# A change to a kernel

A Trainium2 kernel in raw Bass. Each change is traced through the code before it is run; then its result is given, and at the end why.

## The inputs

From the reference program:

~~~python
D_MODEL = 1024
BATCH = 1
SEQ = 1024
DEPTH = 1
DEC_BATCH = 8
DEC_SEQ = 1
PAST_LEN = 4096
PAGE_SIZE = 128
N_GROUPS = 4
W_GRP = D_MODEL // N_GROUPS
HEAD_DIM = 64
H_A = W_GRP // HEAD_DIM
H_C = W_GRP // HEAD_DIM
H_M = 4
HEAD_DIM_M = W_GRP // H_M
G_B = 4
GB_DIM = W_GRP // G_B
CHUNK = 128
QBLK = 128
C_PAIRS = ((128, 1), (512, 4), (2048, 16))
C_WIN = 2048
N_MEM = 256
N_BUCKETS = 32
MAX_DIST = 2048
CONV_W = 3
D_FF = ((8 * D_MODEL // 3 + 127) // 128) * 128
FORGET_BIAS_MEAN = 2.0
EPS = 1e-6
NEG = -1e30
PROJ_WIDTHS = (W_GRP, W_GRP, W_GRP, H_A, W_GRP, W_GRP, W_GRP, W_GRP, W_GRP, W_GRP)
D_IN = sum(PROJ_WIDTHS)
kernel_name = 'hybrid_fox_sgu_dilated_mem_decoder_step'
_drawn_inputs = setup_inputs
def setup_inputs(seed: int = 0) -> dict:
    key = jax.random.key(seed)
    ks = iter(jax.random.split(key, 40))
    def nrm(shape, scale=1.0):
        return scale * jax.random.normal(next(ks), shape, jnp.float32)
    n_pages = PAST_LEN // PAGE_SIZE
    n_used = DEC_BATCH * n_pages
    n_pool = n_used + (n_used + 3) // 4
    cw = min(C_WIN, PAST_LEN)
    page_table = jax.random.permutation(next(ks), n_pool)[:n_used].reshape(DEC_BATCH, n_pages).astype(jnp.int32)
    return {
        'x_prompt': nrm((BATCH, SEQ, D_MODEL)),
        'x_sample': nrm((DEC_BATCH, DEC_SEQ, D_MODEL)),
        'mem_prompt': nrm((BATCH, N_MEM, D_MODEL)),
        'cache_a_k': nrm((DEPTH, n_pool, PAGE_SIZE, H_A, HEAD_DIM)),
        'cache_a_v': nrm((DEPTH, n_pool, PAGE_SIZE, H_A, HEAD_DIM)),
        'cache_a_logf': jax.nn.log_sigmoid(FORGET_BIAS_MEAN + nrm((DEPTH, n_pool, PAGE_SIZE, H_A))),
        'cache_c_k': nrm((DEPTH, DEC_BATCH, cw, H_C, HEAD_DIM)),
        'cache_c_v': nrm((DEPTH, DEC_BATCH, cw, H_C, HEAD_DIM)),
        'cache_mem_k': nrm((DEPTH, DEC_BATCH, N_MEM, H_M, HEAD_DIM_M)),
        'cache_mem_v': nrm((DEPTH, DEC_BATCH, N_MEM, H_M, HEAD_DIM_M)),
        'state_ffn_conv': nrm((DEPTH, DEC_BATCH, CONV_W - 1, 2 * D_FF)),
        'page_table': page_table,
        'norm_mix': 1.0 + nrm((DEPTH, D_MODEL), 0.02),
        'w_in': nrm((DEPTH, D_MODEL, D_IN), D_MODEL ** -0.5),
        'b_forget': FORGET_BIAS_MEAN + nrm((DEPTH, H_A), 0.5),
        'qk_gain': 1.0 + nrm((DEPTH, 6, HEAD_DIM), 0.02),
        'w_spatial': nrm((DEPTH, G_B, CHUNK, CHUNK), CHUNK ** -0.5),
        'b_spatial': 1.0 + nrm((DEPTH, G_B, CHUNK), 0.1),
        'rel_bias': nrm((N_BUCKETS, H_C), 0.1),
        'norm_mem': 1.0 + nrm((DEPTH, D_MODEL), 0.02),
        'w_mem_kv': nrm((DEPTH, D_MODEL, 2 * W_GRP), D_MODEL ** -0.5),
        'norm_out': 1.0 + nrm((DEPTH, D_MODEL), 0.02),
        'w_out': nrm((DEPTH, D_MODEL, D_MODEL), D_MODEL ** -0.5),
        'norm_ffn': 1.0 + nrm((DEPTH, D_MODEL), 0.02),
        'w_up': nrm((DEPTH, D_MODEL, 2 * D_FF), D_MODEL ** -0.5),
        'conv_w': nrm((DEPTH, CONV_W, 2 * D_FF), CONV_W ** -0.5),
        'conv_b': nrm((DEPTH, 2 * D_FF), 0.02),
        'w_down': nrm((DEPTH, D_FF, D_MODEL), D_FF ** -0.5),
    }
def setup_inputs(seed=0):
    import zlib
    import numpy as np
    out = dict(_drawn_inputs(seed))
    spreads = {}
    factors = {'norm_mix': 2.825,
     'norm_mem': 2.837,
     'norm_out': 3.573,
     'norm_ffn': 2.936,
     'conv_b': 5.106}
    for name, (base, spread) in spreads.items():
        noise = np.random.default_rng([zlib.crc32(name.encode()), seed]).standard_normal(out[name].shape)
        drawn = base * np.exp(spread * noise) if base else spread * noise
        out[name] = jnp.asarray(drawn.astype(out[name].dtype))
    for name, factor in factors.items():
        out[name] = (out[name] * factor).astype(out[name].dtype)
    return out
~~~

## The kernel

This version passes the check below. Parts that the changes do not touch are left out, as marked.

~~~python
import math
import numpy as np
import concourse.bass as bass
from concourse import mybir
from concourse.alu_op_type import AluOpType as ALU
from contextlib import ExitStack
P = 128
DM, SEQ, NSAMP, NMEM = 1024, 1024, 8, 256
COLS = NSAMP + SEQ
KC = DM // P
NT = SEQ // P
WG, HD, NH = 256, 64, 4
# ... lines 13 to 15 left out
PAGES, PSZ, NPOOL = 32, 128, 320
# ... lines 17 to 22 left out
ATT, DIL, MEMG = 0, 1, 2
NSET = 12
# ... lines 25 to 71 left out
def build(nc, t):
# ... lines 73 to 77 left out
    with ctx:
# ... lines 79 to 113 left out
        qst0 = at("qst0", [P, NT, P], f32, u10_0)[0]
        kst0 = at("kst0", [P, NT, P], f32, 224416)[0]
        qhl, o = at("qhl", [P, 2, SEQ], f32r, o); khh, o = at("khh", [P, 2, SEQ], f32r, o)
        q1c, o = at("q1c", [P, 2, SEQ], f32r, o); klc, o = at("klc", [HD + 2, 2, SEQ], f32r, o)
# ... lines 118 to 129 left out
        crow, o = at("crow", [4 * NT, 3, P], f32r, o)
# ... lines 131 to 139 left out
        oN, o2 = at("oN", [P, NT, DM], f32, o2)
        att0 = o2
        vst, o2 = at("vst", [P, 2, NT, 2, HD + 1], f32, o2)
        toeC, o2 = at("toeC", [P, 2, SEQ], f32, o2)
        nm, o2 = at("nm", [P, 2, 3], f32, o2)
        rc, o2 = at("rc", [P, 2, 2], f32, o2)
# ... lines 146 to 152 left out
        mkd, o2 = at("mkd", [P, NSET, WG], f32, o2)
        lg0 = o2
        lg, o2 = at("lg", [P, 2, SEQ], f32, o2)
        pts, o2 = at("pts", [P, 2, NT, P], f32, o2)
# ... lines 157 to 195 left out
        ps = ctx.enter_context(nc.psum_tensor("ps", [P, 8, 512], f32))
# ... lines 197 to 215 left out
        scr_c = dram("scr_c", (8, 2, SEQ))
        sems = {}
        def S(name):
            if name not in sems:
                sems[name] = ctx.enter_context(nc.semaphore(name))
            return sems[name]
        units = [(5, 0), (5, 1)] + [(b, tt) for b in range(5) for tt in ["S"] + list(range(NT))]
        UI = {k: i for i, k in enumerate(units)}
# ... lines 224 to 228 left out
        bank = {k: (6 if k[1] == "S" else prompt_no[k] % 4) for k in units}
# ... lines 230 to 233 left out
        NI = {k: i for i, k in enumerate(norm_units)}
        dve_units = [k for k in units if k[0] in NORM or k[0] == 1]
        DI = {k: i for i, k in enumerate(dve_units)}
# ... lines 237 to 262 left out
        def chunk_turns():
            turns = {u: [] for u in range(-1, NU)}
            for b in range(1, 5):
                for kc in range(KC):
                    turns[UI[(b - 1, kc if kc < 4 else 7)]].append(POS[b] * KC + kc)
# ... lines 268 to 271 left out
        NKP = 48
        k_room = {u: 0.0 for u in range(NU)}
        for u_, (b_, t_) in enumerate(units):
# ... lines 275 to 279 left out
        for u_ in range(NU):
            acc_ += k_room[u_]
            while n_ < NKP and acc_ * NKP >= (n_ + 1) * sum(k_room.values()) * 0.999:
                K_AT[u_].append(n_)
                n_ += 1
        assert n_ == NKP
        K_ASK = {u: [n + 4 for n in K_AT.get(u - 1, ()) if n + 4 < NKP] for u in range(NU)}
        NKA = NSAMP * PAGES // 4
# ... lines 288 to 291 left out
        def load_pages(sp, pool, seq, group, slot, pages=range(4), dst=ring, sem="ring_ld"):
# ... lines 293 to 306 left out
        NCM = len(cm)
# ... lines 308 to 316 left out
        HEADS = [(ATT, hh) for hh in range(NH)] + [(MEMG, 0), (MEMG, 2)] + [(DIL, hh) for hh in range(NH)]
        PAIR = [0, 0, 1, 1, 2, 3, 4, 4, 5, 5]
        PAIR_GROUP = [ATT, ATT, MEMG, MEMG, DIL, DIL]
        STEPS = len(HEADS) * NT
        DORD = [4, 5, 6, 7, 0, 1, 2, 3]
# ... lines 322 to 331 stand in the diff
            return qtile(g) + 1 if two(g // NT) else 4
        def qtile(g):
            H, s = divmod(g, NT)
            return s if not two(H) else ALTERNATE[s] if H + 1 < len(HEADS) else NT - 1 - s
        big_to = [0]
# ... lines 337 to 343 stand in the diff
        V0, V1, V2 = 12, 26, 42
        M0, C0 = 4 * NT, 6 * NT
        v_step = [4 + k for k in range(V0)] + [16 + (k - V0) * 16 // (V1 - V0) for k in range(V0, V1)] + \
            [M0 + (k - V1) * 16 // (V2 - V1) for k in range(V1, V2)] + [C0 + (k - V2) * 23 // (NV - V2) for k in range(V2, NV)]
        V_AT = {}
        for k_, g_ in enumerate(v_step):
            V_AT.setdefault(g_, []).append(k_)
        def vset(k):
            if k < NVA:
                return k // 8, k % 8 == 0, k % 8 == 7
            i = k - NVA
            ends = (3, 6, 8, 10)
            n = next(x for x in range(4) if i < ends[x])
            return 8 + n, i in (0, 3, 6, 8), i + 1 == ends[n]
        def v_total(k):
            return sum(32 if n < NVA else 16 for n in range(k % 4, k + 1, 4))
        def v_total_sp(k):
            return sum(32 for n in range(k % 4, min(k + 1, NVA), 4))
        def k_total(n):
            return 64 * (n // 4 + 1) if n < NKA else 64 * (NKA // 4) + 16 * ((n - NKA) // 4 + 1)
        V_PAIR = {}
        for k_ in range(NVA):
            V_PAIR.setdefault(max(v_step[k_ - 4], 3) if k_ >= 4 else 0, []).append(k_)
        SET_END = {}
# ... lines 368 to 374 stand in the diff
            sp.dma_start(prm_a[:, :], t["prm"][:, 0:PR["gain"][1]]).then_inc(S("prm_ld"), 16)
            def w_load(q):
                b, kc = divmod(q, KC)
# ... lines 378 to 399 left out
            def outputs(k):
# ... lines 401 to 414 left out
                for i, d in enumerate(dst):
                    sp.dma_start(d[r, :], z[:, i * WG:(i + 1) * WG]).then_inc(so, 16)
            def pair(x, hp):
                return x[:, hp * P:(hp + 1) * P].rearrange("(t p) c -> p t c", p=P)
            def qk_load(hp):
                grp, par = PAIR_GROUP[hp], hp % 2
                nk = 2 if grp == MEMG else NT
                qd, kd = (qst0, kst0) if hp == 0 else (qst[:, par], kst[:, par])
                sp.dma_start(qd[:, :, :], pair(scr_q[grp], hp % 2)).then_inc(S(f"qk_ld{par}"), 16)
                sp.dma_start(kd[:, 0:nk, :], pair((o_ka, o_kc, o_mk)[grp], hp % 2)).then_inc(S(f"qk_ld{par}"), 16)
# ... lines 425 to 428 left out
            def k_load(n):
                sp.wait_ge(S("k_used"), n - 3)
                if n < NKA:
                    load_pages(sp, kpool, n // 8, n % 8, n % 4)
                else:
                    cm_load(sp, ring[:, n % 4], n - NKA, S(f"ring_ld{n % 4}"), "k")
            for u, k in enumerate(units):
# ... lines 436 to 467 left out
                if k in ((4, 6), (4, 7)):
                    k_load(NKP + k[1] - 6)
                if k == (3, 0):
                    sp.wait_ge(S("crow"), 3)
                    for half, parts in ((0, (0, 1)), (1, (2, 2))):
                        for i, part in enumerate(parts):
                            sp.dma_start(scr_c[4 * half:4 * half + 4, i].rearrange("h (t p) -> h t p", p=P), crow[:, part, :].bitcast(f32))\
                                .then_inc(S("crow_dram"), 16)
                    sp.dma_start(t["o_lf"], lf[:, :]).then_inc(S("out"), 16)
            def v_load(hp):
                grp, par = PAIR_GROUP[hp], hp % 2
                nk = 2 if grp == MEMG else NT
                for a in range(2):
                    c = (hp % 2) * P + a * HD
                    src = (o_va, o_vc, o_mv)[grp][:, c:c + HD].rearrange("(t p) e -> p t e", p=P)
                    sp.dma_start(vst[:, par, 0:nk, a, 0:HD], src).then_inc(S(f"v_ld{par}"), 16)
            def c_rows(H):
# ... lines 485 to 500 stand in the diff
                    sp.wait_ge(S("zs_norm"), 3)
                    sp.dma_start(scr_qs[1], zs[:, BLK[3][0]:BLK[3][0] + WG]).then_inc(S("qs_dram"), 16)
                    sp.dma_start(scr_qs[2], zs[:, BLK[4][0] + WG:BLK[4][0] + 2 * WG]).then_inc(S("qs_dram"), 16)
                    sp.dma_start(t["o_zs"], zs[:, :]).then_inc(S("out"), 16)
                    v_load(1)
                if g == 8:
                    sp.dma_start(oN[:, :, 2 * WG:3 * WG], scr_b.rearrange("(t p) c -> p t c", p=P)).then_inc(S("ob_ld"), 16)
                for k in V_PAIR.get(g, ()):
                    if k >= V0:
                        sp.wait_ge(S("v_used"), k - 3)
                        load_pages(sp, vpool, k // 8, k % 8, k % 4, (2, 3), vring, "vs_ld")
                if H in (1, 2) and s == 0:
# ... lines 513 to 530 stand in the diff
                    for hh in range(2):
                        toe_load(toeC[:, hh, :], 1 + hh, f"toeC_ld{hh}")
                if g == 44:
                    for d in range(2):
# ... lines 535 to 538 left out
            sp.wait_ge(S("acc_cp"), NSET)
            for q in range(4):
                sp.dma_start(scr_o[q], mkd[32 * q:32 * q + NH, :, :]).then_inc(S("acc_st"), 16)
            sp.wait_ge(S("k_used"), NKA + NCM)
# ... lines 543 to 546 left out
            sp.wait_ge(S("s_nm"), 4 * NT)
# ... lines 548 to 595 left out
        class LoopTargets:
            def __init__(self, eng, last):
                self.eng, self.reg, self.cur, self.base = eng, {}, {}, {}
                self.last = {name: (per, max(per, c)) for name, (per, c) in last.items()}
                for name, (per, c) in self.last.items():
                    self.reg[name] = eng.alloc_register(f"{name}_{len(targets)}")
                    targets.append(name)
                    eng.reg_mov(self.reg[name], c - per)
                    self.cur[name] = c - per
            def wait(self, name, c):
                c += self.base.get(name, 0)
                if c <= self.cur[name]:
                    return
                self.eng.reg_add(self.reg[name], self.reg[name], c - self.cur[name])
                self.cur[name] = c
                self.eng.wait_ge(S("const_ld"), 80)
                self.eng.wait_ge(S(name), self.reg[name])
# ... lines 613 to 618 left out
        class PassTargets:
            def __init__(self, eng):
                self.eng, self.cur = eng, {}
            def wait(self, name, c):
                if c > self.cur.get(name, 0):
                    self.cur[name] = c
                    self.eng.wait_ge(S(name), c)
# ... lines 626 to 649 left out
        def _(pe):
# ... lines 651 to 661 left out
            def stats(half):
# ... lines 663 to 666 left out
                cols = ([(9 + x, 516 + x * P) for x in range(2)],
                        [(0, 0)] + [(1 + tt, NSAMP + tt * P) for tt in range(3)],
                        [(1 + tt, NSAMP + tt * P) for tt in range(3, NT)])[half]
# ... lines 670 to 702 left out
            def prep(H, piece):
                hp, i = PAIR[H], int(piece[1])
                src = (qst if piece[0] == "q" else kst)[:, hp % 2]
                bank_ = 3
                if hp == 0:
                    src = qst0 if piece[0] == "q" else kst0
                if H == 0:
                    bank_ = FIRST[piece]
                T_.wait(f"qk_ld{hp % 2}", 32 * (hp // 2 + 1))
                if H > 0:
                    T_.wait("p_lo", PN[(H, piece)] - 1)
                nb = 2 if piece == "k0" and not two(H) else 4
                for j in range(nb):
                    m = pe.transpose(ps[:, bank_, j * P:(j + 1) * P], src[:, 4 * i + j, :], ident)
                m.then_inc(S("p_tp"), 1)
            for u, k in enumerate(units):
                b, tt = k
                pk = prev_in_bank(k)
                if k == units[NU - 1]:
                    pe.wait_ge(S("ob_ready"), NT)
# ... lines 723 to 725 left out
                    for piece in FIRST:
                        prep(0, piece)
# ... lines 728 to 734 left out
                for kc in range(KC):
# ... lines 736 to 748 left out
                    if tt == NT - 1 or (b == 5 and tt == 1):
# ... lines 750 to 752 left out
                if tt == NT - 1 or (b == 5 and tt == 1):
# ... lines 754 to 778 left out
            def slot_free(g):
                if g >= 2:
                    T_.wait("s_nm" if two((g - 2) // NT) else "s_exp", g - 1)
# ... lines 782 to 791 stand in the diff
                slot_free(g)
                p, bank_ = H % 2, 2 * (g % 2)
                if two(H):
                    K2 = HD + 2 if HEADS[H][0] == ATT else HD
                    q0 = qtile(g) * P
                    for c in range(0, W, 512):
                        w = min(512, W - c)
                        out = ps[:, bank_ + c // 512, 0:w]
                        pe.matmul(out, qhl[:, p, q0:q0 + P], khh[:, p, c:c + w], start=True, stop=False)
                        i = pe.matmul(out, q1c[0:K2, p, q0:q0 + P], klc[0:K2, p, c:c + w], start=False, stop=True)
                else:
                    q_ = qhl if s < 4 else q1c
                    for a in range(2):
                        q0, c = a * 512 + (s % 4) * P, a * NMEM
                        out = ps[:, bank_, c:c + NMEM]
                        pe.matmul(out, q_[:, p, q0:q0 + P], khh[:, p, c:c + NMEM], start=True, stop=False)
                        i = pe.matmul(out, q_[0:HD, p, q0:q0 + P], klc[0:HD, p, c:c + NMEM], start=False, stop=True)
# ... lines 809 to 821 left out
            def pv_(g):
                H, s = divmod(g, NT)
                hp, nb = PAIR[H], nblk(g)
                T_.wait(f"v_ld{hp % 2}", 32 * (hp // 2 + 1))
# ... lines 826 to 839 stand in the diff
                n, first, final = vset(k)
                T_.wait("dve_set", 7)
# ... lines 842 to 849 stand in the diff
                    else:
# ... lines 851 to 857 stand in the diff
            pe.wait_ge(S("q_ones"), 1)
            for g in range(STEPS + 3):
# ... lines 860 to 867 stand in the diff
                for k in V_AT.get(g, ()):
                    v_sum(k)
                if g == STEPS - 6:
                    T_.wait("acc_cp", NSET)
# ... lines 872 to 879 left out
            def turn(x):
# ... lines 881 to 887 left out
                for j in range(KC):
                    src = oS[:, j // 2, (j % 2) * P:(j % 2 + 1) * P] if tt == "S" else oN[:, tt, j * P:(j + 1) * P]
# ... lines 890 to 913 left out
            pe.wait_ge(S("s_o"), STEPS)
# ... lines 915 to 939 left out
            for n, kc in enumerate(DORD):
# ... lines 941 to 1012 left out
        def _(act):
            def split_hi(q):
# ... lines 1015 to 1018 left out
                act.activation(whi[:, q % NW, 0:w], wst[:, q % 4, 0:w], ACT.Copy).then_inc(S("w_hi"), 1)
            def x_hi(i):
# ... lines 1021 to 1024 left out
                act.activation(hhi[:, kc, c], xslot(i), ACT.Copy, scale=gain[:, g, kc:kc + 1]).then_inc(S("x_hi"), 1)
# ... lines 1026 to 1048 left out
            act.wait_ge(S("dve_set"), 1)
            act.wait_ge(S("const_ld"), 80)
            def second_half():
                for i in range(2 * KC, 3 * KC):
                    x_hi(i)
                    x_square(i)
                    if i in (19, 20):
                        act.wait_ge(S("lft_pe"), 4 * (i - 18))
                        act.activation(lft[:, i - 19].rearrange("p h c -> p (h c)"), ps[:, 4 + i - 19, :], ACT.Copy)\
                            .then_inc(S("lft_cp"), 1)
                act.wait_ge(S("lsuf"), 1)
            def bias_copies():
                act.wait_ge(S("rdram"), 32)
                for i in range(2):
                    act.wait_ge(S("lft_pe"), 8 + i + 1)
                    for b4 in range(4):
                        v = ps[:, 4 + i, :].rearrange("p (h b g) -> p b g h", h=NH, b=4)[:, b4]
                        m = act.activation(biasA[:, 4 * i + b4], v, ACT.Copy)
                    m.then_inc(S("lft_cp"), 1)
            for u, k in enumerate(units):
# ... lines 1069 to 1084 left out
                if b in COPY:
# ... lines 1086 to 1088 left out
                    m = act.activation(dst[:, c0:c0 + w], z[:, c0:c0 + w], ACT.Copy, scale=rx)
# ... lines 1090 to 1102 left out
                if k == (1, NT - 1):
                    act.wait_ge(S("forget"), 1)
                    act.activation(fb[:, :], fb[:, :], ACT.Exp).then_inc(S("fb_act"), 1)
                    act.wait_ge(S("fb_act"), 1)
                    act.activation(fb[:, :], fb[:, :], ACT.Ln, bias=1.0).then_inc(S("fb_act"), 1)
                if k == (2, 4):
                    act.wait_ge(S("csum_pe"), 2)
# ... lines 1110 to 1115 stand in the diff
                i, p = int(piece[1]), H % 2
                if not two(H):
                    for a in range(2):
                        r0 = a * HD
                        if piece[0] == "q":
                            m = act.activation((q1c if i else qhl)[0:HD, p, a * 512:(a + 1) * 512], ps[r0:r0 + HD, 3, 0:512], ACT.Copy,
                                               scale=gcol(H, r0))
                        else:
                            c, z = slice(a * NMEM, (a + 1) * NMEM), ps[r0:r0 + HD, 3, 0:NMEM]
                            act.activation(khh[HD:P, p, c], z, ACT.Copy)
                            m = act.activation(khh[0:HD, p, c], z, ACT.Copy)
# ... lines 1127 to 1129 left out
                if piece[0] == "q":
                    z = ps[r0:r0 + HD, 3 if H else FIRST[piece], 0:512]
                    act.activation(qhl[0:HD, p, c], z, ACT.Copy, scale=gcol(H, r0))
                    m = act.activation(q1c[0:HD, p, c], z, ACT.Copy, scale=gcol(H, r0))
                else:
                    z = ps[r0:r0 + HD, 3 if H else FIRST[piece], 0:512]
                    act.activation(khh[HD:P, p, c], z, ACT.Copy)
                    m = act.activation(khh[0:HD, p, c], z, ACT.Copy)
                m.then_inc(S("p_hi"), 1)
            def ex(g):
                W = P * nblk(g)
                T_.wait("s_nm", g + 1)
                if not two(g // NT):
                    T_.wait("s_tpa", g - 1)
                if two(g // NT):
# ... lines 1145 to 1150 left out
            def eva(g):
                nb = min(4, nblk(g))
                T_.wait("s_tpa", g + 1)
                T_.wait("s_pv", g - 1)
                act.activation(pts[:, g % 2, 0:nb, :].rearrange("p b c -> p (b c)"), ps[:, 4, 0:nb * P],
                               ACT.Copy).then_inc(S("s_eva"), 1)
            def set_copy(n, k):
# ... lines 1158 to 1164 stand in the diff
                act.activation(v, v, ACT.Exp).then_inc(S("e_act"), 1)
            def samp_exp_cm():
                for g, s_ in ((1, sC), (2, sM)):
                    T_.wait("sub", 2 + g)
# ... lines 1169 to 1174 left out
            def o_square(x, tt):
                T_.wait("o_sq", sq_no[0])
                act.activation(osqj[:, :], oN[:, tt, x * WG:(x + 1) * WG], ACT.Square,
                               accum_out=sso[:, 8 * SX[x] + tt:8 * SX[x] + tt + 1]).then_inc(S("o_sq"), 1)
                sq_no[0] += 1
            def value_pages(g):
                for n in V_PAIR.get(g, ()):
                    if n < V0:
# ... lines 1183 to 1185 left out
            for piece in FIRST:
                hi(0, piece)
            act.activation(fb[:, 0:1], fb[:, 0:1], ACT.Exp)
            value_pages(0)
            for g in range(STEPS + 4):
                for n, k in SET_END.get(g - 1, ()):
                    set_copy(n, k)
# ... lines 1193 to 1200 stand in the diff
                if g > 0:
# ... lines 1202 to 1210 stand in the diff
                    T_.wait("dve_set", 7)
                    T_.wait("s_o", 4 * NT)
                    o_square((0, 2)[(g - 40) // 8], (g - 40) % 8)
                if 56 <= g < 64:
                    T_.wait("s_o", 6 * NT)
                    o_square(3, g - 56)
                if g >= STEPS - 4:
                    T_.wait("s_o", g - 3)
                    o_square(1, qtile(g - 4))
            def w_out_hi(d):
# ... lines 1221 to 1223 left out
                act.activation(wohi[:, d % 2], wost[d % 2][:, :, :], ACT.Copy).then_inc(S("wo_hi"), 1)
            def turn_hi(x):
                r = NSAMP if XT[x] == "S" else P
                act.wait_ge(S("ot_pe"), x + 1)
                act.activation(ocols(hhi, x), OBANK(x, r), ACT.Copy).then_inc(S("o_hi"), 1)
# ... lines 1229 to 1241 left out
            def up_hi(i, src):
                half, q4 = i // 2, i % 2
                act.activation(uhi[:, half, 4 * q4:4 * q4 + 4, :].rearrange("p k c -> p (k c)"), src, ACT.Copy)\
# ... lines 1245 to 1257 left out
            for n, kc in enumerate(DORD):
# ... lines 1259 to 1261 left out
                act.activation(hhi[:, kc, :], x2[:, kc, :], ACT.Copy, scale=gain[:, 3, kc:kc + 1]).then_inc(S("h2_hi"), 1)
# ... lines 1263 to 1278 left out
            def chain_hi(w, j, gp, first=False):
                w("cmul", 2 + j + 1, 2)
                if not first:
                    w("f_pe", 4, 12)
                act.activation(ahi[:, gp, j, :], convA[:, :], ACT.Copy).then_inc(S("a_hi"), 1)
# ... lines 1284 to 1287 left out
            def group(w, G, gp, downs, ups):
                first = G == 0 if isinstance(G, int) else False
                for k in range(4):
                    if downs and k < 2:
                        w(f"f_ld{k}", 16 * 3, 48)
                        w("f_pe", 4, 12)
                        act.activation(dhi[:, k, :], fst[:, k], ACT.Copy).then_inc(S("f_hi"), 1)
                    if k == 2:
                        chain_silu(w, 0)
                        chain_hi(w, 0, gp, first)
                    chain_affine(w, k, fts(G, k % 2, k // 2))
                    if first and k >= 2:
# ... lines 1300 to 1304 left out
                chain_hi(w, 1, gp, first)
# ... lines 1306 to 1321 left out
            for k in range(2):
                act.wait_ge(S(f"f_ld{k}"), 16 * (3 + 3 * (NGRP - 2) + 1))
                act.wait_ge(S("f_pe"), 4 + 12 * (NGRP - 2) + 4)
                act.activation(dlast_hi[:, k, :], fst[:, k], ACT.Copy).then_inc(S("f_hi"), 1)
        @block.vector
        def _(dve):
# ... lines 1328 to 1332 left out
            dve.memset(ssx[:, :], 1.0).then_inc(S("dve_set"), 1)
            dve.memset(fa[:, :], 0.0).then_inc(S("dve_set"), 1)
            dve.memset(epsc[:, :], EPS).then_inc(S("dve_set"), 1)
            dve.memset(lmask[:, :], 1.0).then_inc(S("dve_set"), 1)
            dve.wait_ge(S("dve_set"), 4)
            dve.memset(lmask[:, ::PAGES], 0.0).then_inc(S("dve_set"), 1)
# ... lines 1339 to 1380 left out
            def second_half():
# ... lines 1382 to 1385 left out
                dve.wait_ge(S("dve_set"), 5)
# ... lines 1387 to 1435 left out
            def forget(k):
                r = rows(k)
                dve.wait_ge(S("act_z"), UI[k] + 1)
                if k[1] == "S":
                    out = fa[0:r, 32:36]
                    dve.wait_ge(S("dve_set"), 2)
                else:
                    out = fa[:, 0:32].rearrange("p (h t) -> p t h", t=NT)[:, k[1]]
# ... lines 1444 to 1518 left out
            for u, k in enumerate(units):
# ... lines 1520 to 1548 left out
                if k == (1, NT - 1):
# ... lines 1550 to 1577 left out
            def lo(H, piece):
                T_.wait("p_hi", PN[(H, piece)])
                i, p = int(piece[1]), H % 2
                if not two(H):
                    for a in range(2):
                        r0 = a * HD
                        if piece[0] == "q":
# ... lines 1585 to 1587 left out
                        else:
                            c = slice(a * NMEM, (a + 1) * NMEM)
                            m = dve.tensor_tensor(klc[0:HD, p, c], ps[r0:r0 + HD, 3, 0:NMEM], khh[0:HD, p, c].bitcast(f32),
                                                  ALU.subtract)
                    m.then_inc(S("p_lo"), 1)
                    return
                c, r0 = slice(i * 512, i * 512 + 512), p * HD
                if piece[0] == "q":
                    m = dve.scalar_tensor_tensor(out=qhl[HD:P, p, c], in0=ps[r0:r0 + HD, 3 if H else FIRST[piece], 0:512],
                                                 scalar=gcol(H, r0), in1=qhl[0:HD, p, c].bitcast(f32),
                                                 op0=ALU.mult, op1=ALU.subtract)
                else:
                    m = dve.tensor_tensor(klc[0:HD, p, c], ps[r0:r0 + HD, 3 if H else FIRST[piece], 0:512], khh[0:HD, p, c].bitcast(f32),
                                          ALU.subtract)
                m.then_inc(S("p_lo"), 1)
            dve.wait_ge(S("z_done"), NU)
            lo(0, "k0")
            lo(0, "k1")
            finish_norm(pending)
            lo(0, "q1")
            lo(0, "q0")
            dve.memset(vst[:, :, :, :, HD:HD + 1].rearrange("p a t h e -> p (a t h) e"), 1.0).then_inc(S("dve_set"), 1)
            dve.memset(sso[:, :], 1.0)
            dve.memset(sC[:, :, :, :], NEG)
            dve.wait_ge(S("p_lo"), 4)
            dve.memset(ps[:, 7, 0:WG], 0.0).then_inc(S("dve_set"), 1)
            dve.wait_ge(S("ob_out0"), 64)
            dve.wait_ge(S("ob_out1"), 64)
            dve.wait_ge(S("crow_dram"), 64)
            def score(g):
                H, s = divmod(g, NT)
                grp, hh = HEADS[H]
                W = P * nblk(g)
                T_.wait("s_qk", g + 1)
                if two(H):
                    if grp == ATT:
                        T_.wait("toeA_ld", 16)
                        bias_ = toeA[:, 0:W][:, ::-1]
                    else:
                        T_.wait(f"toeC_ld{hh % 2}", 16 * (hh // 2 + 1))
                        bias_ = toeC[:, hh % 2, 0:W][:, ::-1]
# ... lines 1629 to 1638 left out
            def evb(g):
                nb = nblk(g)
                if nb > 4:
                    T_.wait("s_tpb", big_to[g + 1])
                    T_.wait("s_pv", g - 1)
                    dve.tensor_copy(pts[:, g % 2, 4:nb, :].rearrange("p b c -> p (b c)"),
                                    ps[:, 5, 0:(nb - 4) * P]).then_inc(S("s_evb"), 1)
# ... lines 1646 to 1659 stand in the diff
                                      rc[:, g % 2, :].unsqueeze(2).broadcast_to([P, 2, HD]), ALU.mult).then_inc(S("s_o"), 1)
            def cm_dot(i):
                grp, c, b0 = cm[i]
                nk = CROWS[c] if grp == DIL else P
                kv = ring[0:nk, i % 4]
                T_.wait("qb_ld", 32 if grp == DIL else 48)
                T_.wait(f"ring_ld{i % 4}", k_total(NKA + i))
                link(dve.tensor_tensor(kv, kv, qb[0:nk, b0:b0 + 4, :], ALU.mult))
                dst = (sC if grp == DIL else sM)[0:nk, c, b0:b0 + 4, :]
                dve.tensor_reduce(out=dst, in_=kv.rearrange("p b (h e) -> p (b h) e", e=HD), axis=AX.X, op=ALU.add)\
                    .then_inc(S("k_used"), 1)
            def dil_bias():
                T_.wait("k_used", NKA + 6)
# ... lines 1673 to 1685 left out
            def scale_early(tt):
                T_.wait("rs_o", 1)
                dve.tensor_scalar(oN[:, tt, 0:WG], oN[:, tt, 0:WG], rso[:, tt:tt + 1], None, ALU.mult)
                v = oN[:, tt, 2 * WG:4 * WG].rearrange("p (g c) -> p g c", g=2)
                dve.tensor_tensor(v, v, rso[:, 8 + tt:24 + tt:8].unsqueeze(2).broadcast_to([P, 2, WG]), ALU.mult)
            def scale_last(x):
                tt = XT[x]
                T_.wait("rs_o", 2 if x < 4 else 3)
                dve.tensor_scalar(oN[:, tt, WG:2 * WG], oN[:, tt, WG:2 * WG], rso[:, 24 + tt:25 + tt], None, ALU.mult)\
# ... lines 1695 to 1705 left out
            def sample_out(g):
# ... lines 1707 to 1716 left out
                if g < 2:
                    link(dve.tensor_tensor(dd, den, en, ALU.add))
                    link(dve.reciprocal(rd, dd))
# ... lines 1720 to 1724 left out
                else:
                    link(dve.reciprocal(rd, den))
# ... lines 1727 to 1731 left out
            for g in range(STEPS + 3):
                H, s = divmod(g, NT)
                if 0 <= g - 2 < STEPS:
# ... lines 1735 to 1774 stand in the diff
                    w_out(g - 56)
                if g == 58:
                    sample_gate()
# ... lines 1778 to 1830 left out
            for n, kc in enumerate(DORD):
# ... lines 1832 to 1848 left out
            link(dve.reciprocal(rstd_bc[:, :], rstd_bc[:, :]))
# ... lines 1850 to 1938 left out
        def _(pool):
# ... lines 1940 to 1973 left out
            for u, k in enumerate(units):
# ... lines 1975 to 2000 left out
            pool.wait_ge(S("rs_norm"), len(norm_units))
            pool.wait_ge(S("q_ones"), 1)
            pool.memset(q1c[HD:HD + 2, 1, :].bitcast(f32), 1.0).then_inc(S("q_ones"), 1)
# ... lines 2004 to 2014 stand in the diff
                    inverse_rms(rso[:, 0:24], sso[:, 0:24], WG, "rs_o", 1)
                v_load(k)
            pool.wait_ge(S("o_sq"), 28)
# ... lines 2018 to 2022 left out
def kernel(x_prompt, x_sample, mem_prompt, cache_a_k, cache_a_v, cache_a_logf, cache_c_k, cache_c_v,
# ... lines 2024 to 2069 left out
    return (y[NSAMP:].reshape(1, SEQ, DM), y[:NSAMP].reshape(NSAMP, 1, DM),
            heads(r["o_ka"], (1, SEQ)), heads(r["o_va"], (1, SEQ)),
            lf[:, 0:32].reshape(P, NH, NT).transpose(2, 0, 1).reshape(1, 1, SEQ, NH),
# ... lines 2073 to 2078 left out
~~~

## The check

Each version is built for the chip and then run in the instruction-level simulator with its race detector on. The run must end, and the outputs must be finite and agree with the reference within bounds. A version can fail by a data race, a semaphore race, a deadlock, NaN or inf, wrong values, a read of memory that it has not written, or a refusal by the build. The simulator fills memory that was never written with NaN and refuses most reads of bytes that still belong to an earlier tile. The race detector takes semaphore waits and drains, with what follows from them, as order. Queue order serves between TensorE's matmuls and transposes, except in the row-tile case below; on another engine it does not order a compute instruction's write after an earlier compute instruction's read, whatever the distance. It also counts as data races, when nothing orders them, two engines on one PSUM bank and 32-partition quadrant, reads included; two matmuls from different row tiles of one tiling mode into one bank and quadrant; and two Pool instructions in which different Q7 cores both read or both write the same 16 partitions, the cores being counted from each operand's start partition. A wait on an engine's compute instruction covers its earlier compute instructions. Most reads of SBUF or PSUM bytes last written under another tensor's name are refused, padding included.

## Change 1, to the kernel above

~~~diff
--- before.py
+++ after.py
@@ -322,10 +322,15 @@
         XT = [7, 6, 5, 4, 3, 2, 1, 0, "S"]
         SX = {0: 0, 2: 1, 3: 2, 1: 3}
         OCOL = {ATT: 0, DIL: WG, MEMG: 3 * WG}
-        PREP_AT = {1: "q0", 3: "k0", 5: "q1", 6: "k1"}
         ALTERNATE = [7, 0, 6, 1, 5, 2, 4, 3]
+        PREP_TWO = {1: "k0", 3: "k1", 5: "q1", 7: "q0"}
+        PREP_MEM = {1: "k0", 4: "q0", 7: "q1"}
         def two(H):
             return HEADS[H][0] != MEMG
+        def prep_piece(H, s):
+            if H + 1 >= len(HEADS):
+                return None
+            return (PREP_TWO if two(H + 1) else PREP_MEM).get(s)
         def gcol(H, r0):
             return ssx[r0:r0 + HD, 11 + HEADS[H][0]:12 + HEADS[H][0]]
         def nblk(g):
@@ -337,7 +342,7 @@
         for g_ in range(STEPS):
             big_to.append(big_to[-1] + (nblk(g_) > 4))
         FIRST = {"k0": 4, "k1": 5, "q1": 6, "q0": 7}
-        prep_list = [(H, p) for H in range(len(HEADS)) for p in (("q0", "k0", "q1", "k1") if H else FIRST) if p != "k1" or two(H)]
+        prep_list = [(H, p) for H in range(len(HEADS)) for p in ((PREP_TWO if two(H) else PREP_MEM).values() if H else FIRST)]
         PN = {k: i + 1 for i, k in enumerate(prep_list)}
         NVA = NSAMP * PAGES // 4
         NV = NVA + NCM
@@ -368,7 +373,8 @@
         for k_ in range(NV):
             if vset(k_)[2]:
                 SET_END[v_step[k_]] = SET_END.get(v_step[k_], []) + [(vset(k_)[0], k_)]
-        CMK_AT = {24 + 2 * i + (2 if i >= 6 else 0): i for i in range(NCM)}
+        K_STEP = {1 + 2 * i: NKP + i for i in range(NKA - NKP)}
+        CMK_AT = {36 + i + (4 if i >= 6 else 0): i for i in range(NCM)}
         block = ctx.enter_context(nc.Block())
         @block.sync
         def _(sp):
@@ -485,16 +491,14 @@
                 sp.dma_start(klc[HD:HD + 2, H % 2, :].bitcast(f32), scr_c[H]).then_inc(S(f"c_ld{H % 2}"), 16)
             k_load(NKP + 2)
             sp.wait_ge(S("z_done"), NU)
-            sp.wait_ge(S("crow_dram"), 64)
-            c_rows(0)
             v_load(0)
             outputs(units[NU - 2])
             outputs(units[NU - 1])
             c_rows(1)
             for g in range(STEPS):
                 H, s = divmod(g, NT)
-                if g < 16:
-                    k_load(NKP + 3 + g)
+                if g % 2 == 0 and g < 32:
+                    k_load(NKP + 3 + g // 2)
                 if g == 1:
                     qk_load(1)
                 if g == 3:
@@ -513,18 +517,18 @@
                     sp.wait_ge(S("s_qk"), 8 * H)
                     c_rows(H + 1)
                 if s == 0 and H in (2, 3, 4, 6):
-                    sp.wait_ge(S("p_tp"), PN[{2: (1, "k1"), 3: (3, "k1"), 4: (4, "q1"), 6: (5, "q1")}[H]])
+                    sp.wait_ge(S("p_tp"), PN[{2: (1, "q0"), 3: (3, "q0"), 4: (4, "q1"), 6: (5, "q1")}[H]])
                     qk_load({2: 2, 3: 3, 4: 4, 6: 5}[H])
                 if s == 3 and H in (2, 4, 5, 6):
                     sp.wait_ge(S("s_pv"), 8 * H)
                     v_load({2: 2, 4: 3, 5: 4, 6: 5}[H])
-                if g == 18:
+                if g == 33:
                     sp.wait_ge(S("k_used"), NKA)
                     sp.wait_ge(S("qs_dram"), 48)
                     sp.dma_start(qb[:, :, :], bass.AP(scr_qs.tensor, scr_qs[1].offset, [[0, P], [1, 8 * WG]])).then_inc(S("qb_ld"), 16)
                 if g - 1 in CMK_AT and NKA + 3 + CMK_AT[g - 1] < NKA + NCM:
                     k_load(NKA + 3 + CMK_AT[g - 1])
-                if g == 36:
+                if g == 42:
                     sp.wait_ge(S("k_used"), NKA + 6)
                     sp.dma_start(qb[:, :, :], bass.AP(scr_qs.tensor, scr_qs[2].offset, [[0, P], [1, 8 * WG]])).then_inc(S("qb_ld"), 16)
                 if g == 40:
@@ -782,10 +786,12 @@
             def qk(g):
                 H, s = divmod(g, NT)
                 W = P * nblk(g)
-                if g == 1:
-                    T_.wait("p_lo", PN[(0, "q0")])
+                if s == 1 and two(H):
+                    T_.wait("p_lo", PN[(H, "q0")])
+                if s == 4 and not two(H):
+                    T_.wait("p_lo", PN[(H, "q1")])
                 if s == 0:
-                    T_.wait("p_lo", PN[(H, "k1" if two(H) and H else "q1")])
+                    T_.wait("p_lo", PN[(H, "q1" if two(H) else "q0")])
                     if HEADS[H][0] == ATT:
                         T_.wait(f"c_ld{H % 2}", 16 * (H // 2 + 1))
                         T_.wait("q_ones", H % 2 + 1)
@@ -826,14 +832,15 @@
                 T_.wait("dve_set", 7)
                 T_.wait("s_eva", g + 1)
                 T_.wait("s_evb", big_to[g + 1])
-                T_.wait("s_o", g)
+                T_.wait("s_o", g - 1)
+                o0 = 256 * (g % 2)
                 for j in range(nb):
                     if two(H):
-                        i = pe.matmul(ps[:, 6, 0:HD + 1], pts[:, g % 2, j, :], vst[:, hp % 2, j, H % 2, :],
+                        i = pe.matmul(ps[:, 6, o0:o0 + HD + 1], pts[:, g % 2, j, :], vst[:, hp % 2, j, H % 2, :],
                                       start=(j == 0), stop=(j == nb - 1))
                     else:
                         a, m = divmod(j, 2)
-                        i = pe.matmul(ps[:, 6, a * (HD + 1):(a + 1) * (HD + 1)], pts[:, g % 2, j, :], vst[:, hp % 2, m, a, :],
+                        i = pe.matmul(ps[:, 6, o0 + a * (HD + 1):o0 + (a + 1) * (HD + 1)], pts[:, g % 2, j, :], vst[:, hp % 2, m, a, :],
                                       start=(m == 0), stop=(m == 1))
                 i.then_inc(S("s_pv"), 1)
             def v_sum(k):
@@ -842,8 +849,11 @@
                 T_.wait(f"vr_ld{k % 4}", v_total(k))
                 T_.wait(f"vs_ld{k % 4}", v_total_sp(k))
                 T_.wait("e_act", 1 if k < 32 else 2 if k < NVA else 3 if n < 10 else 4)
+                if first and n == 1:
+                    T_.wait("dve_set", 8)
                 if first:
-                    T_.wait("acc_cp", n)
+                    T_.wait("acc_cp", n - 1)
+                a0 = WG * (n % 2)
                 for q in range(4):
                     if k < NVA:
                         e_, v = sA[:, k // 8, 4 * (k % 8) + q, :], vring[:, k % 4, q, :]
@@ -851,7 +861,7 @@
                         grp, c, b0 = cm[k - NVA]
                         nk = CROWS[c] if grp == DIL else P
                         e_, v = (sC if grp == DIL else sM)[0:nk, c, b0 + q, :], vring[0:nk, k % 4, q, :]
-                    m = pe.matmul(ps[32 * q:32 * q + NH, 7, 0:WG], e_, v, start=first, stop=final)
+                    m = pe.matmul(ps[32 * q:32 * q + NH, 7, a0:a0 + WG], e_, v, start=first, stop=final)
                 m.then_inc(S("v_used"), 1)
             pe.wait_ge(S("dve_z"), len(dve_units))
             pe.wait_ge(S("act_z"), NU)
@@ -860,8 +870,8 @@
                 if 0 <= g - 2 < STEPS:
                     tp(g - 2)
                 H, s = divmod(g, NT)
-                piece = PREP_AT.get(s) if H + 1 < len(HEADS) else None
-                if piece and (piece != "k1" or two(H + 1)):
+                piece = prep_piece(H, s)
+                if piece:
                     prep(H + 1, piece)
                 if g < STEPS:
                     qk(g)
@@ -1110,6 +1120,8 @@
                     act.activation(crow[:, 0, :], ps[0:32, 7, 64:64 + P], ACT.Copy).then_inc(S("crow"), 1)
                     act.activation(crow[:, 2, :], ones[0:32, :], ACT.Copy, scale=0.0).then_inc(S("crow"), 1)
             act.wait_ge(S("z_done"), NU)
+            act.wait_ge(S("crow_dram"), 64)
+            act.dma_start(klc[HD:HD + 2, 0, :].bitcast(f32), scr_c[0]).then_inc(S("c_ld0"), 16)
             T_ = PassTargets(act)
             def hi(H, piece):
                 T_.wait("p_tp", PN[(H, piece)])
@@ -1158,7 +1170,7 @@
                 T_.wait("v_used", k + 1)
                 for s4 in range(4):
                     T_.wait(f"zo_out{s4}", 16 * sum(n_out[m[0]] for m in prompt_no if prompt_no[m] % 4 == s4 and m[0] != 2))
-                act.activation(mkd[:, n, :], ps[:, 7, 0:WG], ACT.Copy).then_inc(S("acc_cp"), 1)
+                act.activation(mkd[:, n, :], ps[:, 7, WG * (n % 2):WG * (n % 2) + WG], ACT.Copy).then_inc(S("acc_cp"), 1)
             def samp_exp(half):
                 T_.wait("sub", half + 1)
                 v = sA[:, 4 * half:4 * half + 4].rearrange("p b g h -> p (b g h)")
@@ -1193,8 +1205,8 @@
                 if 0 <= g - 2 < STEPS:
                     eva(g - 2)
                 H, s = divmod(g, NT)
-                piece = PREP_AT.get(s) if H + 1 < len(HEADS) else None
-                if piece and (piece != "k1" or two(H + 1)):
+                piece = prep_piece(H, s)
+                if piece:
                     hi(H + 1, piece)
                 if g < STEPS:
                     ex(g)
@@ -1202,9 +1214,9 @@
                     value_pages(g)
                 if g == 2:
                     samp_exp(0)
-                if g == 20:
+                if g == 35:
                     samp_exp(1)
-                if g == 51:
+                if g == 53:
                     samp_exp_cm()
                 if 40 <= g < 56:
                     T_.wait("ob_ld", 16)
@@ -1646,14 +1658,14 @@
             def out(g):
                 grp, hh = HEADS[g // NT]
                 T_.wait("s_pv", g + 1)
-                col = OCOL[grp] + hh * HD
+                col, o0 = OCOL[grp] + hh * HD, 256 * (g % 2)
                 if two(g // NT):
-                    dve.reciprocal(rc[:, g % 2, 0:1], ps[:, 6, HD:HD + 1]).then_inc(S("s_rc"), 1)
+                    dve.reciprocal(rc[:, g % 2, 0:1], ps[:, 6, o0 + HD:o0 + HD + 1]).then_inc(S("s_rc"), 1)
                     T_.wait("s_rc", g + 1)
-                    dve.tensor_scalar(oN[:, qtile(g), col:col + HD], ps[:, 6, 0:HD], rc[:, g % 2, 0:1],
+                    dve.tensor_scalar(oN[:, qtile(g), col:col + HD], ps[:, 6, o0:o0 + HD], rc[:, g % 2, 0:1],
                                       None, ALU.mult).then_inc(S("s_o"), 1)
                 else:
-                    z = ps[:, 6, 0:2 * (HD + 1)].rearrange("p (a e) -> p a e", a=2)
+                    z = ps[:, 6, o0:o0 + 2 * (HD + 1)].rearrange("p (a e) -> p a e", a=2)
                     dve.reciprocal(rc[:, g % 2, :].unsqueeze(2), z[:, :, HD:HD + 1]).then_inc(S("s_rc"), 1)
                     T_.wait("s_rc", g + 1)
                     dve.tensor_tensor(oN[:, qtile(g), col:col + 2 * HD].rearrange("p (a e) -> p a e", a=2), z[:, :, 0:HD],
@@ -1735,40 +1747,42 @@
                     evb(g - 2)
                 if g < STEPS:
                     score(g)
-                piece = PREP_AT.get(s) if H + 1 < len(HEADS) else None
-                if piece and (piece != "k1" or two(H + 1)):
+                piece = prep_piece(H, s)
+                if piece:
                     lo(H + 1, piece)
                 if g >= 3:
                     out(g - 3)
                 if g == 1:
                     subtract_a(0)
-                if 1 <= g <= 16:
-                    n = NKP + g - 1
+                if g == 2:
+                    dve.memset(ps[:, 7, WG:2 * WG], 0.0).then_inc(S("dve_set"), 1)
+                if g in K_STEP:
+                    n = K_STEP[g]
                     def kw(n=n):
                         T_.wait(f"ring_ld{n % 4}", k_total(n))
                     k_dot(n, n // 8, n % 8, n % 4, qb[:, n // 8:n // 8 + 1, :], kw, lambda: T_.wait("k_mul", n + 1))
-                if g == 17:
+                if g == 32:
                     forget_bias(1)
                     maxima(0, 4, 8)
-                if g == 19:
+                if g == 34:
                     subtract_a(1)
                     new_weight(0)
                 if g in CMK_AT:
                     cm_dot(CMK_AT[g])
-                if g == 36:
+                if g == 43:
                     dil_bias()
                     new_key(1)
                     maxima(1, 0, 8)
-                if g == 45:
+                if g == 50:
                     T_.wait("k_used", NKA + NCM)
                     maxima(2, 0, 8)
-                if g == 50:
+                if g == 52:
                     subtract_cm(1)
                     subtract_cm(2)
                     new_weight(1)
-                if g == 52:
+                if g == 54:
                     key_sums(0)
-                if g == 54:
+                if g == 55:
                     key_sums(1)
                     key_sums(2)
                 if g in (56, 57):
@@ -2004,11 +2018,11 @@
             pool.wait_ge(S("q_ones"), 2)
             max_all(1, 0, 0, 16)
             for k in range(NV):
-                if k == 18:
+                if k == 30:
                     max_all(2, 0, 16, 32)
-                if k == 35:
+                if k == 41:
                     max_all(3, 1, 0, 32)
-                if k == 43:
+                if k == 49:
                     max_all(4, 2, 0, 32)
                 if k == 66:
                     pool.wait_ge(S("o_sq"), 24)
~~~

### Trace

1. The diff, hunk by hunk.
- Tables: `PREP_TWO`, `PREP_MEM` and `prep_piece` replace `PREP_AT`. `prep_list` and `PN` now follow their order.
- `K_STEP` puts the key products at odd steps 1 to 31, and `CMK_AT` moves to 36 onward.
- sync: `c_rows(0)` and the wait `crow_dram` 64 leave; `k_load` runs at even g < 32; the `p_tp` keys change; the `qb` loads move to 33 and 42.
- `qk`: new `p_lo` waits.
- `pv_`: `s_o` wait relaxed to g - 1; PSUM bank 6 is used at column 0 or 256 by g parity.
- `v_sum`: `acc_cp` wait relaxed to n - 1; bank 7 is used at column 0 or 256 by n parity; `dve_set` 8 for n == 1.
- ACT: starts the `klc` row load for head 0; `set_copy` reads its half of bank 7; `samp_exp` moves to 35 and 53.
- DVE: `out` reads its half of bank 6; a memset of bank 7's second half at g == 2; the sample work moves to later steps.
- Pool: `max_all` moves to k = 30, 41 and 49.

2. Preparation order. For two-tile heads `PN` runs k0, k1, q1, q0 at steps 1, 3, 5, 7. `qk` at s == 0 waits `PN[(H, "q1")]`, which covers k0 and k1. `ALTERNATE[0]` is 7, columns 896 to 1023, inside q1. At s == 1 the tile is 0, inside q0, and the added wait names q0. The last head uses tiles 7, 6, 5 and so on, also safe. Memory heads run k0, q0, q1: s < 4 reads `qhl` (q0), and s == 4 waits q1. The operands are ready when used.

3. Head 0 keeps the `FIRST` order k0, k1, q1, q0, with indices 1 to 4, so step 0 waits 3 and step 1 waits 4. That agrees with the DVE calls `lo(0, "k0")`, `"k1"`, `"q1"`, `"q0"`.

4. Key loads. SP at g = 0 loads n = 51 and waits `k_used` 48, met once the preceding products are done. At g = 2, n = 52 waits 49, raised by the DVE at g = 1. At g = 30, n = 66 waits 63, raised at g = 29 (n = 62 completes the 63rd). DVE g = 31 does n = 63, so `k_used` reaches 64 and SP's wait for `NKA` at g == 33 is met. No cycle shows here.

5. Cross products: i = 0..5 at 36..41 and i = 6..9 at 46..49. SP's wait for `NKA + 6` at 42 is met at DVE step 41. `dil_bias` at 43 needs the same count, and the step-50 wait needs i = 9 at 49. `v_sum` first needs `e_act` 2 at k = 32, step 38, after `samp_exp(1)` at ACT step 35. It needs 3 at k = 64, step 48 + 22 * 23 // 32 = 63, after step 53. These schedules close. The bodies of `maxima`, `max_all` and `new_weight` are left out.

6. Row load on ACT: `act.wait_ge(S("crow_dram"), 64)` orders it after the four stores of 16. It is a plain SBUF load from an HWDGE engine, and `c_ld0` reaches 16 from it. SP's later `c_rows(2)` follows `s_qk` 8 * H, which lies behind PE's wait on the first load. Clean.

7. Bank 6. The new text is `T_.wait("s_o", g - 1)` and `o0 = 256 * (g % 2)`. A column of 4-byte elements in a 512-column bank means offsets 0 and 1024 bytes, with at most 130 columns used; both halves are in the same 2 KiB bank. For g = 1 the matmul writes columns 256 to 320 on all 128 partitions, while `out(0)` reads columns 0 to 64 on the same partitions. The bytes are disjoint. Is the bank nevertheless shared by two engines without order?

8. Run g = 1. `pv_(1)` waits `s_o` 0, so nothing. `s_eva` 2 is ACT's copy. `s_evb` `big_to[2]`: `nblk(0)` is 8 and `nblk(1)` is 1, so the count is 1, from `evb(0)` at the start of DVE step 2. `out(0)` is issued at DVE step 3 (`out(g - 3)`), after that increment. So of PE's counts `out(0)` waits only `s_pv` 1, from `pv_(0)`, and `pv_(1)` waits nothing that `out(0)` raises.

9. General trip, g = 20. `pv_(20)` waits `s_o` 19, which is `out(18)`. `out(19)` raises `s_o` to 20 and is issued at DVE step 22. The latest other DVE event needed is `evb(20)` at most, which stands before `out(19)` in step 22. `s_eva` 21 leads back to ACT and `score`, also no later than that. The call site of `pv_` is left out; with the loop ending at `STEPS + 3` it fits g - 3, where the printed `qk(23)` waits `s_nm` 22, `score(21)` at DVE step 21, again before `out(19)`. An intervening `prep` waits an earlier piece's `lo`, at least two steps back. No printed line closes the gap.

10. The removed wait `s_o` >= g was the very line that put `out(g - 1)`'s read before `pv_(g)`'s write. The Trainium skill's PSUM page says TensorE writing while VectorE reads the same bank and 32-partition quadrant is a collision even at disjoint columns, and that guarding must be by bank and quadrant. The detector's stated rule is the same.

11. Bank 7 has the same pattern. The DVE memset of `ps[:, 7, WG:2 * WG]` at g == 2 and `v_sum(0)` at PE step 4 share the bank; `v_sum(0)` waits `dve_set` 7, and 8 is only waited for at n == 1. Also `v_sum(8)` with n = 1 waits `acc_cp` 0, so its write at column 256 is unordered with `set_copy(0)` on ACT reading column 0. These are later or parallel instances of the same fault.

12. The forecast: the schedule of waits seems to run through, values would be right if engines never overlapped, and operands stay legal. The halves of banks 6 and 7 are treated as independent buffers although the bank is the unit of conflict. The first to be met is PE `pv_(1)` against DVE `out(0)` in bank 6, or the DVE memset of bank 7 against `v_sum(0)`; both are unordered on every schedule, so a data race is expected.

Verdict before the run: it fails with a data race (chance of passing: 4 in 100).

### Result

The version failed with a data race.

~~~text
PsumBankConflict: PSUM bank conflict (core 0): PE WRITE(ps) and the earlier DVE WRITE(ps) both use PSUM bank 7, partitions 0-31, and nothing orders them: the earlier instruction is DVE instruction #345 and engine PE is only synchronized with DVE instructions through #344.
Prior Instruction I-14152 : DVE Memset out=[dt.float32@ps_set+3840:[[4096, 128], [1, 256]]] mode=Const constant=0  update:S[dve_set]++1
Current Instruction I-6149 :  PE Matmult wait:S[e_act]>=1 out=[dt.float32@ps_set+3584:[[4096, 4], [1, 256]]] in=[dt.float32@vring_78_set:[[4096, 128], [1, 256]], dt.float32@sA_113_set:[[1024, 128], [1, 4]]] start_tensor_calc=True stop_tensor_calc=False tile_size=(128, 32) tile_position=(0, 0) 
~~~

## Trying a fix

Step 11 found it: DVE #345 is the g == 2 memset of bank 7 at byte 3840; PE I-6149 is `v_sum(0)`, holding `dve_set` 7. Bank waits return in `v_sum` and `pv_`; one earlier memset covers both halves. `c_rows(1)` also lost its `crow_dram` wait.

~~~diff
--- before.py
+++ after.py
@@ -495,4 +495,5 @@
             outputs(units[NU - 2])
             outputs(units[NU - 1])
+            sp.wait_ge(S("crow_dram"), 64)
             c_rows(1)
             for g in range(STEPS):
@@ -833,5 +834,5 @@
                 T_.wait("s_eva", g + 1)
                 T_.wait("s_evb", big_to[g + 1])
-                T_.wait("s_o", g - 1)
+                T_.wait("s_o", g)
                 o0 = 256 * (g % 2)
                 for j in range(nb):
@@ -850,8 +851,6 @@
                 T_.wait(f"vs_ld{k % 4}", v_total_sp(k))
                 T_.wait("e_act", 1 if k < 32 else 2 if k < NVA else 3 if n < 10 else 4)
-                if first and n == 1:
-                    T_.wait("dve_set", 8)
                 if first:
-                    T_.wait("acc_cp", n - 1)
+                    T_.wait("acc_cp", n)
                 a0 = WG * (n % 2)
                 for q in range(4):
@@ -1623,5 +1622,5 @@
             dve.memset(sC[:, :, :, :], NEG)
             dve.wait_ge(S("p_lo"), 4)
-            dve.memset(ps[:, 7, 0:WG], 0.0).then_inc(S("dve_set"), 1)
+            dve.memset(ps[:, 7, 0:2 * WG], 0.0).then_inc(S("dve_set"), 1)
             dve.wait_ge(S("ob_out0"), 64)
             dve.wait_ge(S("ob_out1"), 64)
@@ -1755,6 +1754,4 @@
                 if g == 1:
                     subtract_a(0)
-                if g == 2:
-                    dve.memset(ps[:, 7, WG:2 * WG], 0.0).then_inc(S("dve_set"), 1)
                 if g in K_STEP:
                     n = K_STEP[g]
~~~

`dve_set` 7 now covers the whole bank; `acc_cp` n and `s_o` g put each read before the next write of its bank. A tight case, k = 63 and 64 both at step 63, needs ACT step 64's copy, whose needs PE has issued by then. The SP wait orders `c_rows(1)` after the `scr_c` stores. The moved sample work rests partly on left-out bodies, so another hidden fault remains possible, though passing is likelier. Chance of passing: 81 in 100.

The patched version passed the check.

The run confirms that the patched version has no race left that the check sees; it was not run on a chip. The patch cures the fault and gives up only the overlap the column halves were meant to allow; the rest of the change stays. In the first try's cause, "at byte 3840" is false: 3840 is 7 * 512 + 256, counted in fp32 elements. The added `crow_dram` wait was not tested alone, so its need is not proven.

## Why change 1 failed

The deciding rule is that two engines may not use one PSUM bank and 32-partition quadrant unordered, whichever columns they touch. The check states it, and so does the Trainium skill's PSUM page. Before the change, the only printed memset of the bank was counted by `dve_set` 7, and `T_.wait("acc_cp", n)` and `T_.wait("s_o", g)` ordered the reads. On a chip the memset and the matmul would collide in the bank if they overlapped in time; neither version was run on one.

The trace in hindsight. The forecast was right. Step 11 decided it: it named the memset against `v_sum(0)` and that "8 is only waited for at n == 1", which is the pair in the message. Steps 7 to 10 reached a sibling, `pv_(1)` against `out(0)`; by the printed waits it is also unordered, but the message does not name it. The patched version mends both pairs in one run, so the sibling was not tested alone.

Recounted: `big_to[2]` is 1, `K_STEP` ends at 31, k = 32 falls at step 38, k = 64 at step 63.

Step 9 rested on the left-out call site of `pv_`, and step 5 left bodies such as `maxima` unseen. The failing run settled only which conflict is reported first. The patched version ran to the end on the later schedule and passed.

The trace called the row load on ACT clean, but did not ask what the wait removed from SP had ordered for `c_rows(1)`. A later DMA's read is not ordered after an earlier DMA's write by their queue. Parts of `outputs` and of the SP loop are left out, so the printed code does not settle whether the read lacked order.

To carry over. When a PSUM bank is split into column halves for double-buffering, check every pair of engines per bank and 32-partition quadrant, reads and a one-off memset of the new half included, and find the wait that orders each pair, even where the columns are disjoint.
